# A change to a kernel

A Trainium2 kernel in raw Bass. Each change is traced through the code before it is run; then its result is given, and at the end why.

## The inputs

From the reference program:

~~~python
D_MODEL = 1024
BATCH = 1
SEQ = 512
DEPTH = 1
HEAD_DIM = 128
HEADS_PER_GROUP = 4
DILATION_GROUPS = ((128, 1), (512, 4), (2048, 16))
N_GROUPS = 3
ATT_WIDTH = HEADS_PER_GROUP * HEAD_DIM
QKV_WIDTH = N_GROUPS * ATT_WIDTH
BAND_BLOCK = 128
LRU_WIDTH = D_MODEL
LRU_BLOCKS = 16
LRU_BLOCK_DIM = LRU_WIDTH // LRU_BLOCKS
CONV_WIDTH = 4
LRU_C = 8.0
N_BRANCHES = 2
NORM_EPS = 1e-6
NEG_INF = -1e30
SPLIT_SIZES = (QKV_WIDTH, QKV_WIDTH, QKV_WIDTH, ATT_WIDTH, LRU_WIDTH, LRU_WIDTH, N_BRANCHES * D_MODEL)
IN_WIDTH = 3 * QKV_WIDTH + ATT_WIDTH + 2 * LRU_WIDTH + N_BRANCHES * D_MODEL
DEPTH_2 = 2
HEAD_DIM_2 = 64
GM_GROUPS = 4
GM_CHUNK = 128
GM_WIDTH = GM_GROUPS * HEAD_DIM_2
DA_HEADS = 4
DA_QK_DIM = HEAD_DIM_2 // 2
DA_V_DIM = HEAD_DIM_2
DA_QK_WIDTH = DA_HEADS * 2 * DA_QK_DIM
DA_WIDTH = DA_HEADS * DA_V_DIM
NSA_HEADS = 8
NSA_KV_GROUPS = 2
NSA_WIDTH = NSA_HEADS * HEAD_DIM_2
NSA_KV_WIDTH = NSA_KV_GROUPS * HEAD_DIM_2
CMP_LEN = 32
CMP_STRIDE = 16
SLC_LEN = 64
def setup_inputs(seed=0):
    out = dict(first_inputs(seed))
    for name, value in second_inputs(seed + 1).items():
        if name != "x":
            out[name + "_2"] = value
    return out
def setup_inputs(seed=0):
    import zlib
    import numpy as np
    out = dict(_drawn_inputs(seed))
    spreads = {}
    factors = {'b_mod': 4.075,
     'g_pre': 3.17,
     'conv_b': 6.705,
     'b_rg': 64.0,
     'b_ig': 52.069,
     'g_post': 3.913,
     'gm_ln_g_2': 8.0,
     'gm_b_s_2': 2.962,
     'da_lambda_2': 8.0,
     'da_sub_g_2': 6.299,
     'nsa_cmp_pe_2': 48.731}
    for name, (base, spread) in spreads.items():
        noise = np.random.default_rng([zlib.crc32(name.encode()), seed]).standard_normal(out[name].shape)
        drawn = base * np.exp(spread * noise) if base else spread * noise
        out[name] = __import__('jax').numpy.asarray(drawn.astype(out[name].dtype))
    for name, factor in factors.items():
        out[name] = (out[name] * factor).astype(out[name].dtype)
    return out
~~~

## The kernel

This version passes the check below. Parts that the changes do not touch are left out, as marked.

~~~python
import math
import numpy as np
import concourse.bass as bass
from concourse import mybir
F32 = mybir.dt.float32
F32R = mybir.dt.float32r
ALU = mybir.AluOpType
ACT = mybir.ActivationFunctionType
AX = mybir.AxisListType.X
NEG = -1.0e30
BIG = 3.0e38
EPS = 1e-6
S = 512
D = 1024
NK = 8
FULL, H0, H1 = slice(0, 512), slice(0, 256), slice(256, 512)
def host_constants():
# ... lines 18 to 21 left out
    c["ones"] = np.ones((128, 128), np.float32)
# ... lines 23 to 39 left out
    end = np.arange(32) * 16 + 31
    ok = (end[None, None, :] <= q[:, :, None]) & (np.arange(32) < 31)[None, None, :]
# ... lines 42 to 60 left out
    l2 = np.concatenate([co, si, *table(64, end)], 1)
# ... lines 62 to 65 left out
RES = ["ident", "ones", "bones", "tril", "C", "R64", "ca", "any", "quad"]
# ... lines 67 to 72 left out
    def up(self, key, by=1):
        self.n += by
        self.new[key] = self.n
        return self.sem, by
# ... lines 77 to 84 left out
    def up(self, key, lets=None):
        if lets is not None:
            self.let[lets] = (self.name, key)
        return super().up(key)
    def wait_ge(self, sig, key):
        v = sig.value(key)
        if v > self.seen.get(sig.name, 0):
            self.e.wait_ge(sig.sem, v)
            self.seen[sig.name] = v
# ... lines 94 to 100 left out
        before, self.held[i], self.at[key] = self.held[i], key, i
# ... lines 102 to 110 left out
    def add(name, w, c0, n, k0=0, nk=NK, kind="split"):
# ... lines 112 to 216 left out
def build(nc, A, out, old):
# ... lines 218 to 245 left out
    ident, ones = cst["ident"], cst["ones"]
    tmp = [sb(f"tmp{i}", 512) for i in range(5)]
    vec, small, rstd, nacc = sb("vec", 480), sb("small", 512), sb("rstd", 512), sb("nacc", 512)
# ... lines 249 to 254 left out
    sq7 = tmp[4]
# ... lines 256 to 286 left out
    rs2 = mg[0]
# ... lines 288 to 403 left out
    def dve_w(name, ahead=1, last=1):
        for i, h in due("dve", name, ahead, last):
            dve.wait_ge(w_hi, (i, h))
            o, r = half(w_los[place_of[i]], i, h)
            nc.vector.tensor_tensor(o, r, half(w_his[place_of[i]], i, h)[0].bitcast(F32), ALU.subtract).then_inc(
                *w_lo.up((i, h)))
# ... lines 410 to 462 left out
                    hook(i, k)
    def natural_block(name, key, t, u, tb):
        sl = slice(tb * 128, tb * 128 + 128)
        n = units[name][2]
        for k in range(NK):
            w1, w2 = u(k)
            nc.tensor.matmul(t[:, 0:n], h_lo[:, k, sl], w1, start=k == 0, stop=False)
            nc.tensor.matmul(t[:, 0:n], h_hi[:, k, sl], w2, start=False, stop=False)
            m = nc.tensor.matmul(t[:, 0:n], h_hi[:, k, sl], w1, start=False, stop=k == NK - 1)
        m.then_inc(*pe.up(key))
        unit_end[name, 0] = unit_end[name, 1] = key
    def ended(name):
        return unit_end[name, halves(index[name]) - 1]
    def turn(o, i):
        n = i.shape[0]
        return nc.tensor.transpose(o, i, ident[0:n, 0:n])
    H, AA = (h_hi, h_lo), (a_hi, a_lo)
    plan = ada_plan()
    ada = [(st, j) + job for st in ("b", ("f", 0, 0), ("f", 0, 1), ("f", 1, 0)) for j, job in enumerate(plan[st])]
    ada_no = {(st, j): n for n, (st, j, *_) in enumerate(ada)}
    ada_end = {st: ada_no[st, len(plan[st]) - 1] if plan[st] else None for st in plan}
    side_in = [sig(f"side{i}_in") for i in range(3)]
    swa = [sb(f"swa{i}", 2048, at=phase1 + 8192 * i) for i in range(3)]
    swb = [sb(f"swb{i}", 1024, at=at_a + 4096 + 16384 * i) for i in range(2)]
    swf = [sb(f"swf{i}", 2048, at=at_swf + 8192 * i) for i in range(3)]
    acc4 = [nacc[:, 0:256], nacc[:, 256:512], rstd[:, 0:256], rstd[:, 256:512]]
    acc4f = [nacc[:, 0:256], nacc[:, 256:512], tmp[4][:, 0:256], tmp[4][:, 256:512]]
    def ada_slot(n):
        st, j = ada[n][:2]
        if st == "b":
            return (j % 3, swa[j % 3]) if j < 8 else (j % 2, swb[j % 2])
        return j % 3, swf[j % 3]
    def ada_acc(n):
        st, j, _, _, wd, _ = ada[n]
        return (acc4 if st == "b" else acc4f)[j % 4][:, 0:wd]
    def sp_ada(n):
        st, j, w, c0, wd, _ = ada[n]
        i, t = ada_slot(n)
        same = [m for m in range(n) if ada_slot(m)[0] == i]
        if same:
            sp.wait_ge(dve, ("acc", same[-1]))
        nc.sync.dma_start(view(t, NK, wd), wview(w, c0, wd, 0, NK)).then_inc(*side_in[i].up(n, 16))
    def dve_ada(n):
        st, j, w, c0, wd, m = ada[n]
        i, t = ada_slot(n)
        v, acc = view(t, NK, wd), ada_acc(n)
        cv = csil[:, 8:16] if m else csil[:, 0:8]
        dve.wait_ge(side_in[i], n)
        if j >= 4:
            dve.wait_ge(pe, ("ada", n - 4))
        nc.vector.tensor_scalar(acc, v[:, 0, :], cv[:, 0:1], None, ALU.mult).then_inc(*dve.up(("acc0", n)))
        for k in range(1, NK):
            dve.wait_ge(dve, PREV)
            nc.vector.scalar_tensor_tensor(acc, v[:, k, :], cv[:, k:k + 1], acc, ALU.mult, ALU.add).then_inc(
                *dve.up(("acc", n) if k == NK - 1 else ("acc", n, k)))
    def pe_ada(n, ring):
        wd = ada[n][4]
        t = bank(("ada", n), ring)
        pe.wait_ge(dve, ("acc", n))
        for i in range(0, wd, 128):
            m = turn(t[:, i:i + 128], ada_acc(n)[:, i:i + 128])
        m.then_inc(*pe.up(("ada", n)))
    def dve_mod(n):
        st, j, w, c0, wd, m = ada[n]
        q, k = c0 // 128, wd // 128
        d = mod[m][:, q:q + k]
        dve.wait_ge(pe, ("ada", n))
        nc.vector.tensor_reduce(d, ps.of(("ada", n))[:, 0:wd].rearrange("p (m n) -> p m n", m=k), AX, ALU.add).then_inc(
            *dve.up(("mod0", n), lets=("ada", n)))
        dve.wait_ge(dve, PREV)
        bias = V(f"b_ada{m - 1}" if m else "b_mod")
        nc.vector.tensor_tensor(d, d, bias[:, q:q + k], ALU.add).then_inc(*dve.up(("mod", n)))
    COLS = (H0, H1, FULL)
    def act_square(st, c, hv, by):
        o = nacc if c == 0 else sq7 if c == NK - 1 else tmp[(c - 1) % 3]
        act.wait_ge(dve, by)
        if 0 < c < NK - 1 and c > 3:
            act.wait_ge(dve, ("na", st, c - 3, 2))
        src = outin if st == "b2" else x
        nc.scalar.activation(o[:, COLS[hv]], src[:, c, COLS[hv]], ACT.Square).then_inc(*act.up(("sq", st, c, hv)))
# ... lines 543 to 556 stand in the diff
            nc.scalar.preload_act_table_set("natural_log_exp_and_others")
            tables[0] = "ln_exp"
    def act_rstd(st, hv, key, lets, rstd=rstd):
        cols = COLS[hv]
        act.wait_ge(pe, key)
        ln_exp()
        nc.scalar.activation(rstd[:, cols], ps.of(lets)[:, cols], ACT.Ln, scale=1.0 / D, bias=eps_c).then_inc(
            *act.up(("ln", st, hv), lets=lets))
        act.wait_ge(act, PREV)
        nc.scalar.activation(rstd[:, cols], rstd[:, cols], ACT.Exp, scale=-0.5).then_inc(*act.up(("rstd", st, hv)))
    def act_modulate(st, hv, add, h_free, between=None):
        cols = COLS[hv]
        for c in range(NK):
            y = tmp[c % 4][:, cols]
            if c == 0 and h_free is not None:
                act.wait_ge(pe, h_free)
            act.wait_ge(dve, ("y", st, hv, c))
            nc.scalar.activation(h_hi[:, c, cols], y, ACT.Identity, bias=add[:, c:c + 1]).then_inc(*act.up(("hh", st, hv, c)))
            for f in (between or {}).get(c, ()):
                f()
    def dve_modulate(st, hv, mul, add, between=None, rstd=rstd):
        cols = COLS[hv]
        def low(c):
            dve.wait_ge(act, ("hh", st, hv, c))
            nc.vector.scalar_tensor_tensor(h_lo[:, c, cols], tmp[c % 4][:, cols], add[:, c:c + 1],
                                           h_hi[:, c, cols].bitcast(F32), ALU.add, ALU.subtract).then_inc(
                                               *dve.up(("h", st, hv, c)))
        for c in range(NK):
            if c == 0:
                dve.wait_ge(act, ("rstd", st, hv))
            if c >= 4:
                dve.wait_ge(dve, ("h", st, hv, c - 4))
            elif hv == 1:
                dve.wait_ge(dve, ("h", st, 0, c + 4))
            nc.vector.scalar_tensor_tensor(tmp[c % 4][:, cols], x[:, c, cols], mul[:, c:c + 1], rstd[:, cols], ALU.mult,
                                           ALU.mult).then_inc(*dve.up(("y", st, hv, c)))
            if c:
                low(c - 1)
            for f in (between or {}).get(c, ()):
                f()
        low(NK - 1)
    def act_split(key, c, src, by):
        act.wait_ge(dve, by)
        nc.scalar.activation(a_hi[:, c, :], src, ACT.Copy).then_inc(*act.up(("ah",) + key))
    def dve_split(key, c, src):
        dve.wait_ge(act, ("ah",) + key)
        nc.vector.tensor_tensor(a_lo[:, c, :], src, a_hi[:, c, :].bitcast(F32), ALU.subtract).then_inc(*dve.up(("a",) + key))
    TAIL = (4, 5, 6, 7)
    def pe_tail(st, nxt, blocks, nk, rows):
        for hv in range(2):
            for c, (name, u, c0) in zip(TAIL, blocks):
                key = ("t", st, c, hv)
                dense(name, [(key, bank(key, F_DENSE))], u, c0, AA, nk, rows=rows, cols=COLS[hv])
                if (c, hv) == (4, 1):
                    if nxt == "end":
                        pe_columns(0)
                    else:
                        pe_sums(nxt, 0)
                if (c, hv) == (6, 1) and nxt == "end":
                    for hf in range(2):
                        pe_finish(0, hf)
    def dve_xup(st, key, c, hv, gain):
        dve.wait_ge(pe, key)
        nc.vector.scalar_tensor_tensor(x[:, c, COLS[hv]], ps.of(key)[:, COLS[hv]], gain[:, c:c + 1], x[:, c, COLS[hv]],
                                       ALU.mult, ALU.add).then_inc(*dve.up(("x",) + key, lets=key))
    def first_of(st):
        return [("dq", st[1]), ("dk", st[1])] if st[0] == "m" else [("g", st, 0), ("u", st, 0)]
    def act_tail(st, nxt):
        ln_exp()
        for c in TAIL:
            act_square(nxt, c, 0, ("x", "t", st, c, 0))
            if c < 6 and nxt != "end":
                act_w(first_of(nxt)[0], 0, c - 4)
    def dve_tail(st, nxt, gain):
        for c in TAIL:
            dve_xup(st, ("t", st, c, 0), c, 0, gain)
            if c > 4:
# ... lines 634 to 639 stand in the diff
    def dve_second(st, b4, gain):
# ... lines 641 to 647 stand in the diff
    ssq, rs4, half_b, lam4 = small[:, 280:284], small[:, 284:288], small[:, 384:400], small[:, 240:248]
    def load_vectors(queue, g):
        r0 = 0
        for name, ap, n in groups[g]:
            if name.startswith("sub_g"):
                for hh in range(2):
                    queue.dma_start(vs[g][r0:r0 + 1, hh * 64:hh * 64 + 64], ap).then_inc(*ld_v[g].up(g, 16))
            else:
                queue.dma_start(vs[g][r0:r0 + n, 0:128], ap).then_inc(*ld_v[g].up(g, 16))
            r0 += n
    def sp_start():
        nc.sync.dma_start(res[:, 0:256], A["k_res"][:, 0:256]).then_inc(*ld_res[0].up(0, 16))
        for tb in range(4):
            nc.sync.dma_start(xs[tb][:, :], A["x"][0, tb * 128:tb * 128 + 128, :]).then_inc(*ld_x[tb].up(0, 16))
        for q in range(4):
            for a in range(2):
                nc.sync.dma_start(mw[q][:, :, a * 256:a * 256 + 256],
                                  wview(("w_mod", 0), a * 1024 + q * 256, 256, 0, NK)).then_inc(*ld_mw[q][a].up(0, 16))
            if q < 2:
                sp_raw(q)
            if q == 1:
                load_vectors(nc.sync, 1)
        sp_raw(2)
        sp.wait_ge(pool, "wg0")
        for t_, n in ((wrg, "w_rg"), (wig, "w_ig")):
            for par in range(2):
                d = t_[par * 64:par * 64 + 64, :].rearrange("p (c j) -> p c j", c=8)[:, :, par * 64:par * 64 + 64]
                nc.sync.dma_start(d, A[n][0].rearrange("(c t) i j -> t i c j", t=2)[par]).then_inc(*ld_wg.up(0, 16))
        nc.sync.dma_start(res[:, 256:], A["k_res"][:, 256:]).then_inc(*ld_res[1].up(0, 16))
        for g in range(2, len(groups)):
            load_vectors(nc.sync, g)
    def pe_vectors(g):
        n = vspan[g][1] - vspan[g][0]
        t = bank(("vec", g), (6,) if g < 2 else B_AUX)
        pe.wait_ge(ld_v[g], g)
        turn(t[:, 0:n], vs[g][0:n, 0:128]).then_inc(*pe.up(("vec", g)))
    def dve_vectors(g):
        a, b = vspan[g]
        dve.wait_ge(pe, ("vec", g))
        nc.vector.tensor_copy(vec[:, a:b], ps.of(("vec", g))[:, 0:b - a]).then_inc(*dve.up(("vec", g), lets=("vec", g)))
    def pe_start():
        pe.wait_ge(ld_res[0], 0)
        for tb in range(4):
            for hf in range(2):
                t = bank(("xt", tb, hf), B_DENSE)
                pe.wait_ge(ld_x[tb], 0)
                for c in range(4):
                    m = turn(t[:, c * 128:c * 128 + 128], xs[tb][:, (hf * 4 + c) * 128:(hf * 4 + c) * 128 + 128])
                m.then_inc(*pe.up(("xt", tb, hf)))
            if tb == 0:
                pe_vectors(0)
    def pe_rstd():
        t = bank(("nrm", "b1"), (7,))
        pe.wait_ge(dve, "diag")
        nc.tensor.matmul(t[:, :], ones, nacc[:, :], start=True, stop=True).then_inc(*pe.up(("nrm", "b1")))
    def pe_rows(q):
        t = bank(("mt", q), (4, 5))
        for a in range(2):
            pe.wait_ge(ld_mw[q][a], 0)
        pe.wait_ge(pool, "cb")
        for k in range(PRESUM[q], NK):
            nc.tensor.matmul(t[:, :], cb[k][:, :], mw[q][:, k, :], start=k == PRESUM[q], stop=False)
    def pe_presum(q):
        pe.wait_ge(dve, ("msum", q))
        nc.tensor.matmul(ps.of(("mt", q))[:, :], ones, msum[q][:, :], start=False, stop=True).then_inc(*pe.up(("mt", q)))
    def pe_norm(st, hv, cs):
        t = bank(("nrm", st, hv), F_AUX) if cs[0] == 0 else ps.of(("nrm", st, hv))
        for c in cs:
            pe.wait_ge(act, ("sqp", st, hv, c))
            nc.tensor.matmul(t[:, COLS[hv]], ones, tmp[c % 4][:, COLS[hv]], start=c == 0, stop=c == NK - 1).then_inc(
                *pe.up(("nrm", st, hv, c)))
    def act_norm(st, hv, c):
        act.wait_ge(dve, ("xo", hv, c))
        if c >= 4:
            act.wait_ge(pe, ("nrm", st, hv, c - 4))
        nc.scalar.activation(tmp[c % 4][:, COLS[hv]], x[:, c, COLS[hv]], ACT.Square).then_inc(*act.up(("sqp", st, hv, c)))
    def act_start():
        load_vectors(nc.scalar, 0)
        for tb in range(4):
            if tb == 2:
# ... lines 728 to 763 left out
    def dve_start():
# ... lines 765 to 774 left out
        for tb in range(4):
            nc.vector.tensor_scalar(nacc[:, tb * 128:tb * 128 + 128], ident, rs4[:, tb:tb + 1], None, ALU.mult).then_inc(
# ... lines 777 to 781 left out
        dve_w(("U", 0), 0)
        dve_low(0)
        dve_presum(1)
        dve_w(("U", 1), 0)
# ... lines 786 to 813 left out
    def dve_xn(q):
        dve.wait_ge(pe, ("nrm", "b1"))
        dve.wait_ge(dve, ("xt", 3, 1))
        for c in (2 * q, 2 * q + 1):
            nc.vector.tensor_tensor(xn[c][:, :], x[:, c, :], ps.of(("nrm", "b1"))[:, :], ALU.mult).then_inc(
                *dve.up(("xn", c), lets=("nrm", "b1") if c == NK - 1 else None))
    def dve_shift_scale(q):
# ... lines 821 to 824 left out
        for n in range(4):
            nc.vector.tensor_tensor_reduce(nacc[:, n * 128:n * 128 + 128], ps.of(("mt", q))[:, n * 128:n * 128 + 128], ident,
# ... lines 827 to 839 left out
    def pool_start():
# ... lines 841 to 846 left out
        for k in range(min(PRESUM), NK):
            v.tensor_scalar(cb[k][:, :], ones, csil[:, k:k + 1], None, ALU.mult).then_inc(
# ... lines 849 to 868 left out
        then(v.tensor_scalar(lam4, w3, -4.0, None, ALU.mult), "end")
# ... lines 870 to 917 left out
    def act_root(p):
        for c in (2 * p, 2 * p + 1):
            act.wait_ge(dve, ("om", c))
            nc.scalar.activation(tmp[c % 2 * 2][:, :], tmp[c % 2 * 2][:, :], use(ACT.Sqrt), scale=0.25).then_inc(
                *act.up(("sq", c)))
# ... lines 923 to 937 left out
    def dve_gates_of(p):
        for c in (2 * p, 2 * p + 1):
            l_, i_ = la[c % 4][:, :], ii[c % 4][:, :]
            dve.wait_ge(act, ("r", c))
            dve.wait_ge(pool, ("lam", "end"))
# ... lines 943 to 954 left out
    def dve_scan(p):
        for c in (2 * p, 2 * p + 1):
            i_, th = ii[c % 4][:, :], tmp[c % 2 * 2][:, :]
            dve.wait_ge(act, ("sq", c))
# ... lines 959 to 1048 left out
    def act_recurrent():
# ... lines 1050 to 1059 left out
        for p in (1, 2):
            nxt = ("L", p + 1) if p == 1 else ("Mb", 0)
# ... lines 1062 to 1066 left out
            act_w(nxt, 0, 0)
            act_gates_of(p)
            act_w(nxt, 0)
# ... lines 1070 to 1085 left out
    def dve_recurrent():
        dve_w(("L", 0), 0)
        dve_conv(0)
        dve_conv(1)
        dve_w(("U", 2), 0)
# ... lines 1091 to 1094 left out
        dve_w(("L", 1), 0, 0)
        dve_gates_of(0)
        dve_w(("L", 1), 0)
        dve_decay(0)
        for p in (1, 2):
            nxt = ("L", p + 1) if p == 1 else ("Mb", 0)
            dve_conv(2 * p + 2)
            dve_w(("U", 3) if p == 1 else ("L", 3), 0)
            dve_conv(2 * p + 3)
            dve_scan(p - 1)
            dve_w(nxt, 0, 0)
            dve_gates_of(p)
            dve_w(nxt, 0)
            dve_decay(p)
        dve_scan(2)
        dve_w(("Mb", 1), 0)
        dve_gates_of(3)
        dve_decay(3)
        dve_w(("pb", 0), 0, 0)
        dve_scan(3)
        dve_w(("pb", 0), 0)
        for s, name in enumerate(B_UNITS):
# ... lines 1117 to 1119 left out
            dve_w(name)
# ... lines 1121 to 1178 left out
        before = None
# ... lines 1180 to 1274 left out
        before = None
# ... lines 1276 to 1371 left out
    def dve_attention():
        att = None
        for s, name, j, done in att_sequence():
# ... lines 1375 to 1377 left out
            for m in range(4 if name[0] == "pa" else 2):
# ... lines 1379 to 1383 left out
                if m == 0:
                    dve_w(name, 1, 0 if name[0] == "G" else 1)
# ... lines 1386 to 1410 left out
                if m == 0 and name[0] == "G":
                    dve_att_end(done)
                    dve_w(name)
# ... lines 1414 to 1420 left out
    def pe_out():
        us = {}
        for hv in range(2):
            for q in range(4):
                if hv == 0:
                    us[q] = unit(("wo", q))
                if (hv, q) == (0, 0):
                    dense(("wo", q), [(("wo", c, hv), bank(("wo", c, hv), W_DENSE)) for c in range(2)], us[q], 0, H, NK,
                          lambda k: pe.wait_ge(dve, ("h", "wo", 0, k)), cols=COLS[hv])
                    continue
                for m in range(2):
                    key = ("wo", q * 2 + m, hv)
                    dense(("wo", q), [(key, bank(key, W_DENSE))], us[q], m * 128, H, NK, cols=COLS[hv])
                    if key == ("wo", 0, 1):
                        pe_sums("b2", 0)
                    elif key == ("wo", 2, 1):
                        pe_norm(("f", 0, 0), 0, (0, 1, 2, 3))
                    elif key == ("wo", 4, 1):
                        pe_norm(("f", 0, 0), 0, (4, 5, 6, 7))
    def act_wo(c, hv):
        cols = COLS[hv]
        o = nacc if c == 0 else sq7 if c == NK - 1 else tmp[(c - 1) % 3]
        act.wait_ge(pe, ("wo", c, hv))
        act.wait_ge(dve, "gp")
        act.wait_ge(dve, ("h", "wo", 0, c))
        nc.scalar.activation(outin[:, c, cols], ps.of(("wo", c, hv))[:, cols], ACT.Copy, scale=gp[:, c:c + 1]).then_inc(
            *act.up(("z", c, hv)))
        if 3 < c < NK - 1:
            act.wait_ge(dve, ("na", "b2", c - 3, hv))
        nc.scalar.activation(o[:, cols], ps.of(("wo", c, hv))[:, cols], ACT.Square).then_inc(
            *act.up(("sq", "b2", c, hv), lets=("wo", c, hv)))
    def act_out():
        for c in range(NK):
            act.wait_ge(dve, ("pa", c))
            if c == 0:
                act.wait_ge(pe, ended(("Ma", 3)))
            nc.scalar.activation(h_hi[:, c, :], outin[:, c, :], ACT.Copy).then_inc(*act.up(("hh", "wo", 0, c)))
        for c in range(NK):
            if c in (0, 2, 4):
                act_w(("wo", c // 2))
            act_wo(c, 0)
        st = ("f", 0, 0)
        ln_exp()
        act_wo(0, 1)
        act_rstd("b2", 0, ("nrm", "b2", 0), ("nrm", "b2", 0))
        for c in range(NK):
            act_norm(st, 0, c)
            if c == 1:
                act_wo(1, 1)
            elif c == 3:
                act_w(("wo", 3), 1, 0)
                act_wo(2, 1)
            elif c == 5:
                act_wo(3, 1)
        act_w(("wo", 3))
        act_wo(4, 1)
    def dve_wo_split(c):
        dve.wait_ge(act, ("hh", "wo", 0, c))
        nc.vector.tensor_tensor(h_lo[:, c, :], outin[:, c, :], h_hi[:, c, :].bitcast(F32), ALU.subtract).then_inc(
            *dve.up(("h", "wo", 0, c)))
    def dve_x(hv, between):
        cols = COLS[hv]
        def add(c):
            dve.wait_ge(dve, ("on", hv, c))
            nc.vector.tensor_tensor(x[:, c, cols], x[:, c, cols], outin[:, c, cols], ALU.add).then_inc(
                *dve.up(("xo", hv, c)))
        dve.wait_ge(act, ("rstd", "b2", hv))
        for c in range(NK):
            dve.wait_ge(act, ("z", c, hv))
            nc.vector.tensor_tensor(outin[:, c, cols], outin[:, c, cols], rstd[:, cols], ALU.mult).then_inc(
                *dve.up(("on", hv, c)))
            if c:
                add(c - 1)
            for f in between.get(c, ()):
                f()
        add(NK - 1)
    def dve_out():
        nc.vector.tensor_tensor(gp, mod[0][:, 16:24], V("g_post"), ALU.mult).then_inc(*dve.up("gp"))
        for c in range(4, NK):
            dve_wo_split(c)
# ... lines 1501 to 1507 stand in the diff
        dve_w(("wo", 3), 1, 0)
        dve_nacc("b2", 3, 1)
        dve_w(("wo", 3))
    def sp_out():
        for q in range(4):
            sp_raw(index["wo", q] + 2)
    def pe_first(st, units_, ring):
        us = [(name, unit(name), [(key, bank(key, ring)) for key in keys]) for name, keys in units_]
        for hv in range(2):
            for name, u, fills in us:
                def hook(j):
                    if hv or before(st) is None and name == us[0][0] and j != 3:
                        return
                    if before(st) is None and name == us[0][0]:
                        pe_sums("b2", 1)
                    elif before(st) is None and j in (1, 3, 5):
                        pe_norm(st, 1, {1: (0, 1), 3: (2, 3, 4), 5: (5, 6, 7)}[j])
                    elif before(st) is not None and name == us[0][0] and j == 4:
                        pe_sums(st, 1)
                dense(name, fills if hv else [(None, t) for _, t in fills], u, 0, H, NK,
                      lambda k: pe.wait_ge(dve, ("h", st, hv, k)), cols=COLS[hv], hook=hook)
    def act_to_h(st, add, h_free, b4, first):
        if b4 is None:
            act_rstd(st, 0, ("nrm", st, 0, 7), ("nrm", st, 0), rs2)
            act_modulate(st, 0, add, h_free, {1: [lambda: act_wo(5, 1)], 2: [lambda: act_w(first[1], 0, 0)],
                                              4: [lambda: act_wo(6, 1)], 5: [lambda: act_w(first[1], 0)],
                                              7: [lambda: act_wo(7, 1)]})
            return
        act_rstd(st, 0, ("nrm", st, 0), ("nrm", st, 0))
        act_square(st, 4, 1, ("x", "t", b4, 4, 1))
        second = act_second(st, b4)
        second[2] = [lambda: act_w(first[1], 0, 0)]
        second[4] = [lambda: act_w(first[1], 0)]
        act_modulate(st, 0, add, h_free, second)
    def act_to_h2(st, add, b4):
        if b4 is None:
            act_rstd("b2", 1, ("nrm", "b2", 1), ("nrm", "b2", 1))
            for c in range(NK):
                act_norm(st, 1, c)
            act_rstd(st, 1, ("nrm", st, 1, 7), ("nrm", st, 1), rs2)
        else:
            act_rstd(st, 1, ("nrm", st, 1), ("nrm", st, 1))
        act_modulate(st, 1, add, None)
    def dve_to_h(st, add, b4, gain):
# ... lines 1552 to 1557 stand in the diff
            dve_w(first_of(st)[1], 0)
    def before(st):
        return {("f", 0, 0): None, ("m", 0): ("f", 0, 0), ("f", 0, 1): ("m", 0), ("f", 1, 0): ("f", 0, 1),
                ("m", 1): ("f", 1, 0), ("f", 1, 1): ("m", 1), "end": ("f", 1, 1)}[st]
    def after(st):
        return {("f", 0, 0): ("m", 0), ("m", 0): ("f", 0, 1), ("f", 0, 1): ("f", 1, 0), ("f", 1, 0): ("m", 1),
                ("m", 1): ("f", 1, 1), ("f", 1, 1): "end"}[st]
    def ffn_units(st):
        n = 0
        for g, (f0, nf) in enumerate(GROUPS):
            for f in range(f0, f0 + nf, 2):
                yield n, ("g", st, f)
                yield n + 1, ("u", st, f)
                n += 2
            for q in range(4):
                yield n, ("d", st, g, q)
                n += 1
    def pe_ffn(st):
        first = ada_no.get((st, 0), 0)
        for n, name in ffn_units(st):
            if name[0] != "d":
                f = name[2]
                if n == 0:
                    pe_first(st, [((kind, st, 0), [(kind, st, 0), (kind, st, 1)]) for kind in "gu"], F_DENSE)
                elif n > 1:
                    u = unit(name)
                    for m in range(2):
                        key = (name[0], st, f + m)
                        dense(name, [(key, bank(key, F_DENSE))], u, m * 128, H, NK)
            else:
                _, _, g, q = name
                nf = GROUPS[g][1]
                if g == 2 and q == 2:
                    us = [("d", st, g, q_) for q_ in (2, 2, 3, 3)]
                    us = [(n_, unit(n_)) for n_ in us]
                    pe_tail(st, after(st), [(n_, u, i % 2 * 128) for i, (n_, u) in enumerate(us)], nf, range(nf))
                elif q == 0:
                    dense(name, [(("d", st, g, c), bank(("d", st, g, c), F_DENSE)) for c in range(2)], unit(name), 0, AA, nf,
                          lambda k: pe.wait_ge(dve, ("a", st, GROUPS[g][0] + k)))
                elif (g, q) != (2, 3):
                    u = unit(name)
                    for m in range(2):
                        key = ("d", st, g, q * 2 + m)
                        dense(name, [(key, bank(key, F_DENSE))], u, m * 128, AA, nf)
            if 0 <= n - 2 < len(plan[st]):
                pe_ada(first + n - 2, F_AUX)
    def act_ffn(st):
        _, l, i = st
        md = mod[1 + l]
        add = md[:, 48 * i:48 * i + 8]
        b4 = before(st)
        block2[0] = True
        h_free = ("wo", 7, 0) if b4 is None else ("gu", b4[1], 1) if b4[0] == "m" else ("u", b4, 21)
        act_to_h(st, add, h_free, b4, [("g", st, 0), ("u", st, 0)])
        for n, name in ffn_units(st):
            if n == 0:
                act_to_h2(st, add, b4)
                act_w(("u", st, 0), 1, 0)
            elif name[2:] != (2, 3):
                act_w(name)
            if name[0] == "g":
                for f in (name[2], name[2] + 1):
                    act.wait_ge(pe, ("g", st, f))
                    if f >= 4:
                        act.wait_ge(dve, ("a", st, f - 4))
                    nc.scalar.activation(tmp[f % 4][:, :], ps.of(("g", st, f))[:, :], use(ACT.Silu)).then_inc(
                        *act.up(("silu", st, f), lets=("g", st, f)))
            elif name[0] == "u":
                for f in (name[2], name[2] + 1):
                    g = min(f // 8, 2)
                    if g:
                        act.wait_ge(pe, ("d", st, g - 1, 7))
                    act_split((st, f), f - GROUPS[g][0], tmp[f % 4][:, :], ("mul", st, f))
            elif name[2] == 2:
                q = name[3]
                if q == 0 and plan[st]:
                    act.wait_ge(pe, ("ada", ada_end[st]))
                if q < 2:
                    for c in (2 * q, 2 * q + 1):
                        act_square(after(st), c, 2, ("x", "d", st, 2, c))
# ... lines 1638 to 1647 left out
    def dve_ffn(st):
# ... lines 1649 to 1651 left out
        add = md[:, k * 8:k * 8 + 8]
# ... lines 1653 to 1657 left out
        for n, name in ffn_units(st):
            if n == 0:
                if b4 is None:
                    dve_x(1, {})
                dve_modulate(st, 1, mu, add, None, rs2 if b4 is None else rstd)
            if name[2:] != (2, 3):
                dve_w(name)
# ... lines 1665 to 1674 left out
            elif name[0] == "d":
# ... lines 1676 to 1678 left out
                elif (g, q) != (2, 3):
                    for c in (2 * q, 2 * q + 1):
                        dve_xup(st, ("d", st, g, c), c, 2, hg)
                        if g == 2 and c > 1:
                            dve_nacc(after(st), c - 1, 2)
                    if g == 2 and q == 1:
                        dve_nacc(after(st), 3, 2)
# ... lines 1686 to 1749 left out
    def pe_da(l):
        od = [None]
        def step(s):
# ... lines 1753 to 1784 left out
            if s in (12, 20):
# ... lines 1786 to 1788 left out
                nc.tensor.matmul(t[:, :], cst["bones"], nacc[:, :], start=True, stop=True).then_inc(*pe.up(("db", l, c)))
# ... lines 1790 to 1804 left out
    def dve_da(l):
# ... lines 1806 to 1821 left out
        for s in range(22):
# ... lines 1823 to 1841 left out
            if s in (17, 21):
# ... lines 1843 to 1845 left out
                nc.vector.scalar_tensor_tensor(nacc[:, :], o, lv[:, 7:8], rstd[:, :], ALU.mult, ALU.mult).then_inc(
                    *dve.up(("dx", l, c)))
                dve_split((("m", l), 2 + c), 2 + c, nacc[:, :])
            yield
    def act_da(l):
# ... lines 1851 to 1856 left out
        for s in range(22):
# ... lines 1858 to 1872 left out
            if s in (11, 19):
# ... lines 1874 to 1880 left out
                nc.scalar.activation(nacc[:, :], o, ACT.Square).then_inc(*act.up(("dsq", l, c)))
# ... lines 1882 to 1888 left out
            if s in (17, 21):
                c = s // 21
                act_split((("m", l), 2 + c), 2 + c, nacc[:, :], ("dx", l, c))
# ... lines 1892 to 1929 left out
    def act_hidden_silu(l, m):
# ... lines 1931 to 1934 left out
        nc.scalar.activation(z, z, use(ACT.Ln), bias=ones[0:64, 0:1]).then_inc(*act.up(("h4", l, m)))
# ... lines 1936 to 2057 left out
    def pe_nsa(l):
# ... lines 2059 to 2111 left out
        def bias_rows():
            t = bank(("bs", l), N_TR)
            pe.wait_ge(ld_bs, l)
            for g in range(4):
                m = nc.tensor.matmul(t[g % 2 * 64:g % 2 * 64 + 64, g // 2 * 128:g // 2 * 128 + 128], ones[0:1, 0:64],
# ... lines 2117 to 2311 left out
        st = ("m", l)
        pe_first(st, [((n, l), [(n, l, 0), (n, l, 1)]) for n in ("dq", "dk")], M_FIRST)
# ... lines 2314 to 2411 left out
    def act_mixer(l):
        st, b4 = ("m", l), ("f", l, 0)
        add = mod[1 + l][:, 24:32]
# ... lines 2415 to 2496 left out
        nxt = after(st)
        for c in range(4):
            act_square(nxt, c, 2, ("x", "o2", l, c))
        act_tail(st, nxt)
    def dve_mixer(l):
        st, b4 = ("m", l), ("f", l, 0)
        md = mod[1 + l]
        add, gain = md[:, 24:32], md[:, 40:48]
# ... lines 2505 to 2521 left out
        dve_w(("xa", l))
        dve_rope(l, 0)
        dve_rope(l, 1)
        dve_w(("dv", l))
# ... lines 2526 to 2535 left out
        dve_w(("nq", l, 0), 2, 0)
        steps(1)
        dve_rope(l, 4)
        dve_w(("nq", l, 0), 2)
# ... lines 2540 to 2542 left out
        dve_w(("nq", l, 1), 2, 0)
        steps(1)
        dve_rope(l, 6)
        dve_w(("nq", l, 1), 2)
# ... lines 2547 to 2556 left out
        dve_w(("kk", l), 2, 0)
        steps(1)
        dve_rope(l, 8)
        dve_w(("kk", l), 2)
# ... lines 2561 to 2565 left out
        dve_w(("vv", l), 2)
# ... lines 2567 to 2572 left out
        for name in (("gv", l), ("gu", l)):
            next(nsa)
            dve_w(name, 1, 0)
            next(nsa)
            dve_w(name)
            for _ in range(6):
                next(nsa)
        for c in range(NK):
            for _ in range(2):
                next(nsa)
            if c % 4 < 2:
                dve_w(("o1", l, c // 4), 1, c % 4)
# ... lines 2585 to 2587 left out
        dve_w(("o2", l, 0))
        dve_w(("o2", l, 1))
        nxt = after(st)
        for c in range(4):
            dve_xup(st, ("o2", l, c), c, 2, gain)
            if c > 1:
                dve_nacc(nxt, c - 1, 2)
        dve_nacc(nxt, 3, 2)
        dve_tail(st, nxt, gain)
# ... lines 2597 to 2640 left out
    def pe_columns(hv):
        t = bank(("nrm", "end", hv), F_AUX)
        if hv:
            pe_finish(2, 1, (4, 5, 6))
        pe.wait_ge(dve, ("na", "end", 6, hv))
        pe.wait_ge(act, ("sq", "end", 7, hv))
        for tb in (2 * hv, 2 * hv + 1):
            cols = slice(tb * 128, tb * 128 + 128)
            nc.tensor.matmul(t[:, tb:tb + 1], nacc[:, cols], ones[:, 0:1], start=True, stop=False)
            m = nc.tensor.matmul(t[:, tb:tb + 1], sq7[:, cols], ones[:, 0:1], start=False, stop=True)
        m.then_inc(*pe.up(("nrm", "end", hv)))
# ... lines 2652 to 2667 left out
    def act_columns(hv):
        act.wait_ge(pe, ("nrm", "end", hv))
        cols = slice(2 * hv, 2 * hv + 2)
        nc.scalar.activation(fin_rs[:, cols], ps.of(("nrm", "end", hv))[:, cols], ACT.Ln, scale=1.0 / D, bias=eps_c).then_inc(
            *act.up(("ln", "end", hv), lets=("nrm", "end", hv)))
        act.wait_ge(act, PREV)
        nc.scalar.activation(fin_rs[:, cols], fin_rs[:, cols], ACT.Exp, scale=-0.5).then_inc(*act.up(("rstd", "end", hv)))
    def act_finish(tb, hf):
        key = ("out", tb, hf)
        act.wait_ge(pe, key)
        act.wait_ge(act, ("rstd", "end", tb // 2))
        nc.scalar.activation(end_slot(2 * tb + hf)[:, :], ps.of(key)[:, :], ACT.Identity, scale=fin_rs[:, tb:tb + 1]).then_inc(
            *act.up(key, lets=key))
    def act_end():
        b4 = ("f", 1, 1)
        act_columns(0)
        for c in (4, 5, 6):
            act_square("end", c, 1, ("x", "t", b4, c, 1))
        act_finish(0, 0)
        act_finish(0, 1)
        act_square("end", 7, 1, ("x", "t", b4, 7, 1))
# ... lines 2689 to 2696 left out
    def dve_end():
        b4 = ("f", 1, 1)
        def gain(c, hv=None):
            cols = FULL if hv is None else COLS[hv]
            dve.wait_ge(act, ("sq", "end", c, 2 if hv is None else hv))
            nc.vector.tensor_scalar(x[:, c, cols], x[:, c, cols], V("final_g", c, 1), None, ALU.mult).then_inc(
                *dve.up(("fin", c) if hv is None else ("fin", hv, c)))
        def finish(tb, hf):
            key = ("out", tb, hf)
            dve.wait_ge(pe, key)
            dve.wait_ge(act, ("rstd", "end", tb // 2))
# ... lines 2708 to 2711 left out
        dve_nacc("end", 4, 1)
# ... lines 2713 to 2715 left out
        dve_nacc("end", 5, 1)
# ... lines 2717 to 2720 left out
        dve_nacc("end", 6, 1)
# ... lines 2722 to 2798 left out
def kernel(**inputs):
# ... lines 2800 to 2802 left out
    arrays.update(host_constants())
# ... lines 2804 to 2807 left out
~~~

## The check

Each version is built for the chip and then run in the instruction-level simulator with its race detector on. The run must end, and the outputs must be finite and agree with the reference within bounds. A version can fail by a data race, a semaphore race, a deadlock, NaN or inf, wrong values, a read of memory that it has not written, or a refusal by the build. The simulator fills memory that was never written with NaN and refuses most reads of bytes that still belong to an earlier tile. The race detector takes semaphore waits and drains, with what follows from them, as order. Queue order serves between TensorE's matmuls and transposes, except in the row-tile case below; on another engine it does not order a compute instruction's write after an earlier compute instruction's read, whatever the distance. It also counts as data races, when nothing orders them, two engines on one PSUM bank and 32-partition quadrant, reads included; two matmuls from different row tiles of one tiling mode into one bank and quadrant; and two Pool instructions in which different Q7 cores both read or both write the same 16 partitions, the cores being counted from each operand's start partition. A wait on an engine's compute instruction covers its earlier compute instructions. Most reads of SBUF or PSUM bytes last written under another tensor's name are refused, padding included.

## Change 1, to the kernel above

~~~diff
--- before.py
+++ after.py
@@ -543,14 +543,13 @@
     def dve_nacc(st, c, hv):
         dve.wait_ge(act, ("sq", st, c, hv))
         dve.wait_ge(dve, PREV)
-        nc.vector.tensor_tensor(nacc[:, COLS[hv]], nacc[:, COLS[hv]], tmp[(c - 1) % 3][:, COLS[hv]], ALU.add).then_inc(
+        sq = sq7 if c == NK - 1 else tmp[(c - 1) % 3]
+        nc.vector.tensor_tensor(nacc[:, COLS[hv]], nacc[:, COLS[hv]], sq[:, COLS[hv]], ALU.add).then_inc(
             *dve.up(("na", st, c, hv)))
     def pe_sums(st, hv):
         t = bank(("nrm", st, hv), F_AUX)
-        pe.wait_ge(dve, ("na", st, 6, hv))
-        nc.tensor.matmul(t[:, COLS[hv]], ones, nacc[:, COLS[hv]], start=True, stop=False)
-        pe.wait_ge(act, ("sq", st, 7, hv))
-        nc.tensor.matmul(t[:, COLS[hv]], ones, sq7[:, COLS[hv]], start=False, stop=True).then_inc(*pe.up(("nrm", st, hv)))
+        pe.wait_ge(dve, ("na", st, 7, hv))
+        nc.tensor.matmul(t[:, COLS[hv]], ones, nacc[:, COLS[hv]], start=True, stop=True).then_inc(*pe.up(("nrm", st, hv)))
     tables = [None]
     def ln_exp():
         if tables[0] != "ln_exp":
@@ -634,6 +633,8 @@
                 dve_nacc(nxt, c - 1, 0)
             if 4 < c < 7 and nxt != "end":
                 dve_w(first_of(nxt)[0], 0, c - 5)
+        if nxt != "end":
+            dve_nacc(nxt, 7, 0)
         dve_xup(st, ("t", st, 4, 1), 4, 1, gain)
     def act_second(st, b4):
         return {2 * c - 9: [lambda c=c: act_square(st, c, 1, ("x", "t", b4, c, 1))] for c in TAIL[1:]}
@@ -641,7 +642,8 @@
         def update(c):
             dve_xup(b4, ("t", b4, c, 1), c, 1, gain)
         return {0: [lambda: dve_nacc(st, 4, 1)], 1: [lambda: update(5)], 2: [lambda: dve_nacc(st, 5, 1)],
-                3: [lambda: update(6)], 4: [lambda: dve_nacc(st, 6, 1)], 5: [lambda: update(7)],}
+                3: [lambda: update(6)], 4: [lambda: dve_nacc(st, 6, 1)], 5: [lambda: update(7)],
+                6: [lambda: dve_nacc(st, 7, 1)]}
     ld_res, ld_v = [sig(f"res{i}_in") for i in range(2)], [sig(f"vec{g}_in") for g in range(len(groups))]
     ld_x, ld_mw = [sig(f"x{i}_in") for i in range(4)], [[sig(f"mw{q}{a}_in") for a in range(2)] for q in range(4)]
     ld_wg = sig("gates_in")
@@ -1501,7 +1503,7 @@
         for c in range(NK):
             if c in (0, 2, 4):
                 dve_w(("wo", c // 2))
-            if 0 < c < 7:
+            if c:
                 dve_nacc("b2", c, 0)
         dve_x(0, {4: [lambda: dve_nacc("b2", 1, 1)]})
         dve_nacc("b2", 2, 1)
@@ -1552,6 +1554,7 @@
         if b4 is None:
             dve_modulate(st, 0, mu, add, {0: [lambda: dve_nacc("b2", 4, 1)], 2: [lambda: dve_nacc("b2", 5, 1)],
                                           4: [lambda: dve_w(first_of(st)[1], 0, 0)], 5: [lambda: dve_nacc("b2", 6, 1)]}, rs2)
+            dve_nacc("b2", 7, 1)
             dve_w(first_of(st)[1], 0)
         else:
             dve_modulate(st, 0, mu, add, dve_second(st, b4, gain))
~~~

### Trace

1. The diff, hunk by hunk.
 - `dve_nacc`: the source becomes `sq7` (`tmp[4]`) when c is 7, otherwise still `tmp[(c - 1) % 3]`; it raises `("na", st, c, hv)`.
 - `pe_sums`: one matmul `ones` x `nacc` with start and stop both true, one wait `("na", st, 7, hv)`. The `sq7` matmul and the wait on `("sq", st, 7, hv)` go.
 - `dve_tail`: `dve_nacc(nxt, 7, 0)` before the `("t", st, 4, 1)` update, except for "end".
 - `dve_second`: slot 6 gains `dve_nacc(st, 7, 1)`.
 - `dve_out`: `if c:` admits c = 7 for ("b2", 7, 0).
 - `dve_to_h`: `dve_nacc("b2", 7, 1)` after the modulate and before `dve_w(first_of(st)[1], 0)`.

2. `dve_nacc` source. `act_square` and `act_wo` both write `nacc if c == 0 else sq7 if c == NK - 1 else tmp[(c - 1) % 3]`. For c = 1, 6, 7 the writes go to tmp[0], tmp[2], tmp[4]. The new read picks tmp[0], tmp[2], tmp[4]. Without the selection c = 7 would read tmp[0]; with it the index matches. `dve.wait_ge(act, ("sq", st, c, hv))` orders the ACT write, and `dve.wait_ge(dve, PREV)` orders the previous DVE write of `nacc`. For c = 7 the operands are fp32 SBUF slices of 128 x 256, legal for `tensor_tensor`. Closed.

3. `pe_sums` value. Formerly ones·nacc(0..6) plus ones·sq7; now ones·(nacc(0..6) + sq7). The sum is the same up to fp32 rounding. With start true the Trainium skill's PSUM page says the matmul clears the bits of its bank and quadrants and overwrites, so one matmul is a whole group. The other half of the row can be in another bank call (`("nrm", st, hv)` is keyed by hv), and nothing accumulates across. The increment key `("nrm", st, hv)` stays. Closed.

4. Does every `pe_sums(st, hv)` have its na 7? The calls are `pe_sums("b2", 0)`, `pe_sums("b2", 1)`, `pe_sums(nxt, 0)` in `pe_tail` when nxt is not "end", and `pe_sums(st, 1)` in `pe_first`. The producers are `dve_out`, `dve_to_h` with b4 None, `dve_tail` with `if nxt != "end"`, and `dve_second`. For "end", `pe_columns` keeps `("na", "end", 6, hv)` plus `("sq", "end", 7, hv)` and reads `nacc` and `sq7` separately; no c = 7 add is issued there, so the square is not counted twice. The mixer's call of `dve_to_h` or `dve_second` lies in left-out lines 2505-2521. Those lines already had to supply ("na", ("m", l), 6, 1), and the only printed producer of it is `dve_second`; the rest cannot be seen.

5. ("b2", 0): can PE wait for something behind itself? PE issues all of hv 0, wo 0..7, then ("wo", 0, 1), then `pe_sums("b2", 0)`. ACT runs `act_wo(c, 0)` for c = 0..7; c = 7 waits for ("wo", 7, 0), earlier on PE. DVE's loop at c = 7 waits sq 7, adds, and only then enters `dve_x(0, ...)`, whose wait is ("rstd", "b2", 0). That rstd needs nrm, which needs na 7, which is already issued. ACT's `act_wo(0, 1)` before `act_rstd` needs ("wo", 0, 1), also before `pe_sums`. No cycle.

6. ("b2", 1), the latest-placed producer. PE reaches `pe_sums("b2", 1)` at j = 3 of the first g unit, hv 0. It now needs the add after the whole of `dve_modulate(st, 0, ...)`. DVE trips:
 - c = 0: waits rstd, y0, nacc 4.
 - c = 4: waits h0, y4, low(3), `dve_w(..., 0, 0)`.
 - c = 5: nacc 6.
 - c = 7: y7, low(6). Then low(7) waits ("hh", 7), then nacc 7 waits ("sq", "b2", 7, 1).
 ACT: at c = 7 it waits y7, issues hh7, then `act_wo(7, 1)`, which waits ("wo", 7, 1), "gp" and ("h", "wo", 0, 7), all older. DVE low(7) needs only hh7, and hh7 precedes `act_wo(7, 1)`.
 Could a weight step hold it back on PE? `act_w(first[1], 0)` at ACT c = 5 already preceded sq 7, on which PE waited in the passing kernel. The `dve_w(..., 0, 0)` at c = 4 already preceded na 6. The remaining `dve_w(first_of(st)[1], 0)` stays after the new add, so PE gains no dependence on it. The j = 3 place thus waits longer but no edge points back.

7. What follows in that stage? `act_to_h2` waits nrm ("b2", 1), then squares with `act_norm(st, 1, c)` after `dve_x(1, {})`. DVE's `dve_x(1)` waits ("rstd", "b2", 1), which follows the new add. PE's `pe_norm(st, 1, ...)` hooks are in the u unit, after `pe_sums`. Order is kept.

8. `dve_tail`, hv 0. DVE: xup 4; xup 5, nacc 4; xup 6, nacc 5; xup 7, nacc 6; then nacc 7. ACT's `act_square(nxt, 7, 0, ("x", "t", st, 7, 0))` needs xup 7, issued before. ACT's `act_w` calls at c = 4, 5 already precede it. PE needs na 7 after ("t", 4, 1); DVE's next xup ("t", 4, 1) comes after nacc 7. Could PE need the xup of (4, 1) before `pe_sums`? The nrm bank is in F_AUX while ("t", 4, 1) sits in F_DENSE, so that release is not awaited by the sums. ("t", 5, 1) comes only after the sums. Closed by the pe_tail order.

9. `dve_second`, slot 6. ACT at c = 5 runs `act_square(st, 7, 1, ("x", "t", b4, 7, 1))`; DVE slot 5 runs `update(7)`, whose wait ("t", b4, 7, 1) was issued by PE at the end of the tail. DVE c = 6: waits ("h", 2), y6, low(5) waits hh5, then nacc 7 waits sq 7. ACT issues hh5, then the square once update(7) is done; none needs DVE slot 6. PE waits at j = 4 of the first unit with no DVE work pending on it. Slot 6 was empty and the dictionary is passed directly. Closed.

10. Is the new read of tmp[4] protected from the next writer? The next writers include ACT squares and, on DVE, `acc4f[2]`, which is `tmp[4][:, 0:256]`. The skill gives no same-engine safety from the queue on DVE, so a wait or an explicit drain is needed. `act_rstd` waits nrm; nrm waited na 7; ACT is therefore ordered. DVE waits ("rstd", st, hv) before each modulate, and that covers the nrm and its own na 7 read. `dve_modulate` itself writes `tmp[c % 4]`, never tmp[4]. `acc4f` half 1 covers the H1 columns and falls under the same chain. The "b2" H1 read is covered by `dve_x(1)` waiting ("rstd", "b2", 1).

11. Was the removed PE wait on ACT carrying anything else? DVE waited on sq 7 before na 7, so PE's wait on na 7 implies it. Later PE waits on ACT are emitted by value, since `seen` simply stays lower. The next write of `nacc` (ACT c = 0, or `dve_ada`) comes after nrm by the rstd chain, and PE's read is still the nrm instruction.

12. Weighing. Every printed consumer has its producer, no cycle appears, the reads are ordered and the sum is equal. The riskiest new access is the DVE read of `sq7` for ("b2", 7, 1), with PE waiting mid-unit; it closes on `act_wo(7, 1)` standing behind hh7 while depending only on old work. The left-out mixer call and `due` bodies are the remaining uncertainty. The forecast is a pass.

Verdict before the run: it passes the check (chance of passing: 90 in 100).

### Result

The version passed the check. It also gave the right result on a Trainium2 chip.

## Why change 1 passed

A near version deadlocked:

~~~text
DeadlockException: Deadlock detected!
simulate(): machine quiescent with 58 timeline(s) still parked — deadlock:
  core 0 I-15686: parked on SemWait { wait: SyncWait { sync_type: semaphore, id: 102, ant_name: Some("dve_done"), wait_mode: sem_ge_imm, wait_value: Some(616), wait_reg: None }, receive_overhead_ns: 8 }
  core 0 I-19413: parked on SemWait { wait: SyncWait { sync_type: semaphore, id: 101, ant_name: Some("act_done"), wait_mode: sem_ge_imm, wait_value: Some(244), wait_reg: None }, receive_overhead_ns: 11 }
[cut]
~~~

From that version to this one:

~~~diff
--- before.py
+++ after.py
@@ -1554,6 +1554,6 @@
         if b4 is None:
             dve_modulate(st, 0, mu, add, {0: [lambda: dve_nacc("b2", 4, 1)], 2: [lambda: dve_nacc("b2", 5, 1)],
-                                          4: [lambda: dve_w(first_of(st)[1], 0, 0)], 5: [lambda: dve_nacc("b2", 6, 1)],
-                                          6: [lambda: dve_nacc("b2", 7, 1)]}, rs2)
+                                          4: [lambda: dve_w(first_of(st)[1], 0, 0)], 5: [lambda: dve_nacc("b2", 6, 1)]}, rs2)
+            dve_nacc("b2", 7, 1)
             dve_w(first_of(st)[1], 0)
         else:
~~~

The easiest place to break is `dve_nacc("b2", 7, 1)` in `dve_to_h`. It waits for `("sq", "b2", 7, 1)`. ACT issues that square from `7: [lambda: act_wo(7, 1)]`, which runs only after `act.wait_ge(dve, ("y", st, hv, c))` for c = 7. DVE must therefore issue y 7 before it waits for the square. Here the add stands after the whole `dve_modulate` call, so y 7 and low(7) are already issued.

The near version put the same add in slot 6. Slot 6 runs before trip 7, so DVE waited for the square while ACT waited for y 7, which stood behind DVE's wait. The message shows waits parked on `dve_done` at 616 and `act_done` at 244, likely this pair. Moving the add is the only difference. The rule comes from the code: each engine issues in program order, so a wait must not need anything behind it.

`dve_second` may keep slot 6, because ACT issues that stage's square 7 in slot 5 (2·7 − 9), after y 5.

The values hold because `sq7 if c == NK - 1` matches the writer's choice. PE's wait on `("na", st, 7, hv)` also covers the removed ACT wait, since the add itself waited for the square. The chip run also gave the right result.

The trace in hindsight. The forecast was right. Step 6 decided it: it put y 7 and low(7) before the add, and hh 7 before `act_wo(7, 1)`. It did not say that slot 6 would have closed a cycle.

Step 11 is false in one place: "The next write of `nacc` (ACT c = 0, or `dve_ada`) comes after nrm by the rstd chain". In `act_out`, `act_wo(0, 1)` writes `nacc` before `act_rstd("b2", 0, ...)`. It is harmless because it writes H1 while `pe_sums("b2", 0)` reads H0.

Step 4 left the mixer's producer to left-out lines, and step 12 left the `due` bodies open. The pass settles both for this version.

To carry over. When an add that waits for another engine's result is placed in a `between` slot, find the slot from which that engine issues the result and the handshake in front of it. The add must come after this engine has issued its side of that handshake.
